# A change to a kernel

A Trainium2 kernel in Tile. Each change is traced through the code before it is run; then its result is given, and at the end why.

## The inputs

From the reference program:

~~~python
D_MODEL = 1024
BATCH = 1
SEQ = 256
DEPTH = 1
CTX_LEN = 256
GRID_W = 64
A_HEADS = 4
A_DK = 128
A_DV = 128
A_KW = A_HEADS * A_DK
A_VW = A_HEADS * A_DV
A_CHUNK = 64
B_WIDTH = 512
HYENA_ORDER = 2
HYENA_SHORT = 3
HYENA_EMB = 33
HYENA_BANDS = (HYENA_EMB - 1) // 2
HYENA_FFN = 64
HYENA_FAST_DECAY = 0.3
HYENA_SLOW_DECAY = 1.5
HYENA_TARGET = 1e-2
HYENA_SHIFT = 0.05
HYENA_L1_EPS = 1e-6
D_FF = 2816
N_MOD = 9
RMS_EPS = 1e-6
COL_V = 0
COL_FFW = COL_V + A_VW
COL_FBW = COL_FFW + A_KW
COL_Q = COL_FBW + A_KW
COL_G = COL_Q + A_KW
COL_HY = COL_G + A_VW
COL_MERGE = COL_HY + 3 * B_WIDTH
IN_COLS = COL_MERGE + 2 * D_MODEL
DEPTH_2 = 2
CHUNK = 64
SSD_HEAD_DIM = 64
SSD_WIDTH = D_MODEL // 2
SSD_HEADS = SSD_WIDTH // SSD_HEAD_DIM
SSD_GROUPS = 2
SSD_HPG = SSD_HEADS // SSD_GROUPS
SSD_STATE = 64
SSD_CONV = 4
SSD_XBC = SSD_WIDTH + 2 * SSD_GROUPS * SSD_STATE
RWKV_HEAD_DIM = 64
RWKV_WIDTH = D_MODEL // 4
RWKV_HEADS = RWKV_WIDTH // RWKV_HEAD_DIM
RWKV_DECAY_RANK = 32
def setup_inputs(seed=0):
    out = dict(first_inputs(seed))
    for name, value in second_inputs(seed + 1).items():
        if name != "x":
            out[name + "_2"] = value
    return out
def setup_inputs(seed=0):
    import zlib
    import numpy as np
    out = dict(_drawn_inputs(seed))
    spreads = {}
    factors = {'ctx': 5.38,
     'c_ctx': 4.169,
     'hgrn_lb_logits': 8.0,
     'hyena_conv_b': 4.546,
     'hyena_freq1': 3.112,
     'hyena_freq2': 4.166,
     'ssd_conv_b_2': 4.879,
     'ssd_norm_g_2': 4.275,
     'rwkv_w2_2': 3.471,
     'rwkv_a0_2': 5.182,
     'rwkv_ln_g_2': 8.0,
     'rwkv_ln_b_2': 6.212,
     'gla_b_a_2': 4.635,
     'gla_norm_g_2': 8.0,
     'moe_b_rg_2': 8.0,
     'moe_b_re_2': 5.254}
    for name, (base, spread) in spreads.items():
        noise = np.random.default_rng([zlib.crc32(name.encode()), seed]).standard_normal(out[name].shape)
        drawn = base * np.exp(spread * noise) if base else spread * noise
        out[name] = jnp.asarray(drawn.astype(out[name].dtype))
    for name, factor in factors.items():
        out[name] = (out[name] * factor).astype(out[name].dtype)
    return out
~~~

## The kernel

This version passes the check below. Parts that the changes do not touch are left out, as marked.

~~~python
import math
from contextlib import ExitStack
import numpy as np
import concourse.bass as bass
import concourse.tile as tile
from concourse import mybir
import concourse._compat as _compat
def _warn_once_fixed(msg, *args, **kwargs):
    pass
_compat.warn_once_per_call_stack = _warn_once_fixed
_compat.log.warn_once_per_call_stack = _warn_once_fixed
F32 = mybir.dt.float32
F32R = mybir.dt.float32r
I32 = mybir.dt.int32
U8 = mybir.dt.uint8
AF = mybir.ActivationFunctionType
OP = mybir.AluOpType
# ... lines 18 to 20 left out
T = 256
# ... lines 22 to 34 left out
def _pos_embed():
    q = D // 4
    om = (1.0 / (np.float32(10000.0) ** (np.arange(q, dtype=np.float32) / np.float32(q)))).astype(np.float32)
    rows = T // 64
# ... lines 39 to 45 left out
def _consts():
# ... lines 47 to 51 left out
    rows = [(2 * n + u, 1.0) for u in range(2)] + [(511 - 2 * n - u, -1.0) for u in range(2)]
# ... lines 53 to 57 left out
    tt = (np.arange(T, dtype=fp) / fp(T - 1)).astype(fp)
# ... lines 59 to 78 left out
    rows = np.arange(12)[None] * 128 + p[:, None]
# ... lines 80 to 84 left out
def _layout(inp):
# ... lines 86 to 90 left out
    vecs, off = [], 0
# ... lines 92 to 178 left out
def body(tc, I, out, dump=None, stop=99):
    nc = tc.nc
    V, S, G, PE, SP = _engines(nc)
    dump = dump or (lambda name, ap: None)
    def pool(es, name, bufs=1, space=None, side=None):
        kw = dict(space=space) if space is not None else {}
        if side:
            kw["side"] = side
        return es.enter_context(tc.tile_pool(name=name, bufs=bufs, reuse_waits="tile", **kw))
    es = ExitStack()
    with es:
# ... lines 190 to 194 left out
        split = pool(one, "split", 4)
        small = pool(one, "small", 2)
        ps = pool(one, "ps", 1, PSUM)
        ones = const.tile([128, 256], F32, name="ones")
        V.memset(ones, 1.0)
        vec = const.tile([128, I["vec"].shape[1]], F32, name="vec")
        ident = const.tile([128, 128], F32, name="ident")
# ... lines 202 to 210 left out
        eps6, eps5, eps12, eps64 = (eps[:, i:i + 1] for i in range(4))
        def vcol(name, i=0):
            o, n = VEC[name]
            return vec[:, o + i:o + i + 1]
# ... lines 215 to 251 left out
        def mod_round(r):
            pm = ps.tile([128, 512], F32, name="pm", bufs=1)
# ... lines 254 to 269 left out
            pt = ps.tile([128, 4, 4, 2], F32, name="misc", bufs=1)
# ... lines 271 to 294 left out
        def rms_scale(x):
# ... lines 296 to 301 left out
            rs = small.tile([128, 256], F32, name="rs", bufs=2)
# ... lines 303 to 319 left out
        def half_ffn(work, hx, idx, mi, between=None):
            n = 256 * len(hx)
            mg = small.tile([128, 8, 2], F32, name="mg")
            for g in range(NG):
# ... lines 324 to 330 left out
                hh = work.tile([128, 2, 512], F32R, name="hh")
                hl = work.tile([128, 2, 512], F32R, name="hl")
                for f in range(2):
                    pg = ps.tile([128, 512], F32, name="pg", bufs=2)
# ... lines 335 to 344 left out
                    p = ps.tile([128, 512], F32, name="pd", bufs=2)
# ... lines 346 to 376 left out
            p = ps.tile([128, 512], F32, name="pd", bufs=2)[:64, :256]
            PE.matmul(p, w1, zt, start=True, stop=True)
            sin_of(h1, p, hv(0), hv(1), (a, n))
            p = ps.tile([128, 512], F32, name="pd", bufs=2)[:64, :256]
# ... lines 381 to 388 left out
                    p = ps.tile([128, 512], F32, name="pg", bufs=2)
# ... lines 390 to 396 left out
                pn = ps.tile([128, 512], F32, name="pd", bufs=2)
# ... lines 398 to 415 left out
        with ExitStack() as e1:
# ... lines 417 to 419 left out
            with ExitStack() as e2:
# ... lines 421 to 429 left out
                rs = [rms_scale(x) for x in (hT, hc)]
# ... lines 431 to 445 left out
        with ExitStack() as e1:
# ... lines 447 to 488 left out
                    p = ps.tile([128, 512], F32, name="pg", bufs=2)
# ... lines 490 to 494 left out
            for c in range(2, 6):
                w = w_in(c)
                dr, hs_ = divmod(c - 2, 2)
                hh = slice(2 * hs_, 2 * hs_ + 2)
# ... lines 499 to 521 left out
                pt = ps.tile([128, 4, 128], F32, name="misc", bufs=1)
# ... lines 523 to 535 left out
            st = hgp.tile([128, 2, 4, 256], F32, name="st")
            ks = hgp.tile([128, 4, 256], F32, name="qk", bufs=4)
            V.tensor_add(ks, kx[:, 0], kx[:, 1])
            for tt in range(2):
                p = ps.tile([128, 4, 128], F32, name="pu", bufs=2)
                tk = slice(128 * tt, 128 * tt + 128)
# ... lines 542 to 544 left out
            for lv in range(8):
# ... lines 546 to 559 left out
                for tt in range(2):
                    p = ps.tile([128, 4, 128], F32, name="pu", bufs=2)
                    tk = slice(128 * tt, 128 * tt + 128)
# ... lines 563 to 577 left out
                p = ps.tile([128, 256], F32, name="pd", bufs=2)
# ... lines 579 to 603 left out
            for h in range(2):
                hh = slice(2 * h, 2 * h + 2)
# ... lines 606 to 638 left out
                    pe, po = (ps.tile([128, 512], F32, name="pd", bufs=2) for _ in range(2))
# ... lines 640 to 681 left out
                    p = ps.tile([128, 256], F32, name="pg", bufs=2)
# ... lines 683 to 687 left out
            hpool = pool(es, "hpool", side="right")
            hk = hpool.tile([128, 2, 1024], F32, name="hk")
# ... lines 690 to 700 left out
            yh, yl = ahi[:, :, 256:], alo[:, :, 256:]
# ... lines 702 to 717 left out
                    p = ps.tile([128, 256], F32, name="pd", bufs=2)
# ... lines 719 to 730 left out
        with ExitStack() as e1:
# ... lines 732 to 738 left out
            cen, rs, r2, nrm = (hp.tile([128, 256], F32, name=n) for n in ("cen", "rs2", "r2", "nrm"))
            p = sum_d(sq_w, 256)
            pc = sum_d(None, 256, lambda k: hT[:, k], "pu")
            S.activation(cen, pc[:, :256], AF.Copy)
            S.activation(rs, p[:, :256], AF.Ln, bias=eps6)
            S.activation(r2, rs, AF.Exp, scale=-1.0)
            S.activation(rs, rs, AF.Exp, scale=-0.5)
# ... lines 746 to 750 left out
            S.activation(nrm, nrm, AF.Ln, bias=eps5)
            S.activation(nrm, nrm, AF.Exp, scale=-0.5)
            V.tensor_mul(nrm, nrm, rs)
        act.close()
        one.close()
        if stop <= 3:
            tail.close()
            return
        ringa = pool(es, "ringa", 3)
        lnp = pool(es, "lnp")
        pb = pool(es, "psb", 1, PSUM)
        big = lambda: pb.tile([128, 1024], F32, name="big", bufs=2)
        bank = lambda n="pg": pb.tile([128, 512], F32, name=n, bufs=2)
        cf = const.tile([128, 536], F32, name="cf")
        SP.dma_start(cf, I["cf"])
        strict, incl, blk = cf[:, :128], cf[:, 128:256], cf[:, 256:384]
        smask = cf[:, :256].rearrange("p (u t) -> p u t", u=2)
        iota, w8 = cf[:, 384:448], cf[:, 448:456]
        rowc, lim, prs = cf[:, 456:468], cf[:, 468:516], cf[:, 516:532]
        hmask = cf[:, 532:536]
        CW = -math.exp(-0.5)
        V.tensor_sub(lvl[:, 1], lvl[:, 1], lvl[:, 0])
        cm = lnp.tile([128, 2, 6, 64], U8, name="cm")
        idc = lnp.tile([128, 64], F32, name="idc")
        for b in range(2):
# ... lines 776 to 807 stand in the diff
            mx = pool(mxs, "mx")
            vc = lambda n, i=0: vcol(f"{n}{l}", i)
            fl = lambda x: x.rearrange("p a t -> p (a t)")
            yh = mx.tile([128, 8, 256], F32R, name="yh")
            yl = mx.tile([128, 8, 256], F32R, name="yl")
            misc = mx.tile([128, 256], F32, name="miscp")
            sde = ExitStack()
            ax = pool(sde, "ax")
            ah = ax.tile([128, 8, 256], F32R, name="ah")
            al = ax.tile([128, 8, 256], F32R, name="al")
            if l == 0:
                x, nrm = hT
                for k in range(8):
                    V.scalar_tensor_tensor(x[:, k], x[:, k], vcol("ln_in_g", k), nrm, op0=OP.mult, op1=OP.mult)
                    S.activation(ah[:, k], x[:, k], AF.Identity, bias=vcol("ln_in_b", k))
                    V.scalar_tensor_tensor(al[:, k], x[:, k], vcol("ln_in_b", k), ah[:, k].bitcast(F32),
                                           op0=OP.add, op1=OP.subtract)
                    G.tensor_scalar(x[:, k], x[:, k], vcol("ln_in_b", k), None, op0=OP.add)
                dump("hn", x)
                for tt in range(2):
                    for kq in range(2):
                        p = bank("pd")
                        for k in range(4):
                            PE.transpose(p[:, 128 * k:128 * k + 128], x[:, 4 * kq + k, 128 * tt:128 * tt + 128], ident)
                        S.activation(hk[:, tt, 512 * kq:512 * kq + 512], p, AF.Copy)
                rwfree()
            else:
                for kq in range(4):
                    p = bank("pd").rearrange("p (k t) -> p k t", k=2)
                    for k in range(2):
                        for tt in range(2):
                            PE.transpose(p[:, k, 128 * tt:128 * tt + 128],
                                         hk[:, tt, 128 * (2 * kq + k):128 * (2 * kq + k) + 128], ident)
# ... lines 841 to 846 left out
            def wsp(t):
                r = []
                for h in range(2):
# ... lines 850 to 853 left out
                    for e, x in ((V, slice(0, 640)), (G, slice(640, 1024))):
                        e.tensor_tensor(lo[:, x], c[:, x], hi[:, x].bitcast(F32), op=OP.subtract)
                    r.append((hi, lo))
                return lambda o, n=128: tuple(x[:, o % 1024:o % 1024 + n] for x in r[o // 1024])
            def slot(c):
                t = ringa.tile([128, 2048], F32, name="wa")
                SP.dma_start(t, I["w_in2"][l, c])
                with ExitStack() as es_:
                    for i in last if c < 2 else ():
                        es_.enter_context(tc.issue_after(i.ins))
                    return wsp(t)
            def proj(w, j):
                p = bank("pg")[:, :256]
# ... lines 867 to 869 left out
            def y_split(t, c):
                S.activation(yh[:, c], t, AF.Copy)
                V.tensor_sub(yl[:, c], t, yh[:, c].bitcast(F32))
            sd = pool(sde, "sd")
            gl = pool(sde, "gl")
            rwe = ExitStack()
            rw = pool(rwe, "rw", side="right")
# ... lines 877 to 879 left out
            wr = lnp.tile([128, 8, 36], F32, name="wr")
            S.dma_start(wr, I["w_r"][l])
            rb = lnp.tile([128, 36], F32, name="rb")
            wrg = lnp.tile([128, 8, 36], F32, name="wrg")
            def router_weights():
                p = bank("pd")
                o = VEC[f"sm{l}"][0] + 2
                PE.matmul(p[:, :36], vec[:36, o:o + 1].to_broadcast([36, 128]), ident[:36, :36], start=True, stop=False)
                for k in range(8):
# ... lines 889 to 894 stand in the diff
            gg_, er, kk, rwv = (rw.tile([128, 2, 256], F32, name=n) for n in ("gg_", "er", "kk", "rwv"))
            wag, wag2 = wg_[:, 0], wg_[:, 1]
            S.dma_start(wag2, I["wag2"][l])
            wa2 = gl.tile([16, 128], F32, name="wa2")
            S.dma_start(wa2, I["wa2"][l])
            rwp = {}
            def shift(p, i, o):
                S.activation(o, p, AF.Identity, scale=omu[:, i:i + 1])
                V.scalar_tensor_tensor(o[:, 1:], p[:, :255], vc("mu", i), o[:, 1:], op0=OP.mult, op1=OP.add)
# ... lines 904 to 906 left out
            def g_rw():
# ... lines 908 to 910 left out
                S.activation(misc, proj(w, 1), AF.Copy)
# ... lines 912 to 914 left out
                for n, i in (("k", 0), ("r", 1), ("v", 2)):
# ... lines 916 to 920 left out
                    if i == 0:
                        for a, b, o in ((0, 32, sg), (32, 64, ai), (64, 128, gg_)):
                            p = bank("pd").rearrange("p (j t) -> p j t", j=2)
                            for j in range(2):
                                PE.matmul(p[:, j], wag2[a:b, 128 * j:128 * j + 128], wag[a:b], start=True, stop=True)
                                if o is sg:
                                    S.activation(sg[:, j], p[:, j], AF.Sigmoid, bias=vc("w0", j))
                                elif o is ai:
                                    S.activation(ai[:, j], p[:, j], AF.Sigmoid, bias=vc("a0", j))
# ... lines 930 to 1040 left out
                for tt in range(2):
                    gs = kk[:, tt]
# ... lines 1043 to 1104 left out
            rows = sd.tile([128, 256], F32, name="rows")
            rt = sd.tile([128, 2, 128], F32, name="rt")
# ... lines 1107 to 1140 left out
            def g_sd():
# ... lines 1142 to 1175 left out
                for c in range(2):
                    py = bank("pg").rearrange("p (c t) -> p c t", c=2)
                    for hp_ in range(2 * c, 2 * c + 2):
# ... lines 1179 to 1189 left out
                        for h in range(2):
# ... lines 1191 to 1194 left out
                            xs = slice(64 * hd, 64 * hd + 64)
# ... lines 1196 to 1221 left out
            def g_gate():
                lg = gl.tile([128, 256], F32, name="kg")
# ... lines 1224 to 1241 left out
            def g_gl():
# ... lines 1243 to 1256 left out
                for tt in range(2):
                    p = bank("pg")[:, :256]
                    tk = slice(128 * tt, 128 * tt + 128)
# ... lines 1260 to 1270 left out
                for lv in range(-1, 8):
# ... lines 1272 to 1287 left out
                    if lv < 7:
# ... lines 1289 to 1292 left out
                        mk = lvl[:, 0, lv].unsqueeze(1).rearrange("p a (n u h) -> p a u n h", u=2, h=h)[:, :, 1]
                        for tt in range(2):
                            V.copy_predicated(up(sa)[:, :, 64 // h * tt:64 // h * (tt + 1)],
                                              mk.to_broadcast([128, 4, 64 // h, h]),
# ... lines 1297 to 1302 left out
                og = qx[:, 0:2]
                p = bank("pd").rearrange("p (j t) -> p j t", j=2)
                for hd in range(4):
                    j, h = divmod(hd, 2)
                    hs = slice(64 * h, 64 * h + 64)
                    c = slice(64 * hd, 64 * hd + 64)
# ... lines 1309 to 1311 left out
                S.activation(og, p, AF.Copy)
                sq = q8[:, 0:2]
                S.activation(sq, og, AF.Square)
                p = bank("pd")
                PE.matmul(p, blk, fl(sq), start=True, stop=True)
                S.activation(fl(sq), p, AF.Ln, scale=1.0 / 64, bias=eps6)
                S.activation(sq, sq, AF.Exp, scale=-0.5)
                V.tensor_mul(gg, gg, sq)
                for j in range(2):
                    V.scalar_tensor_tensor(og[:, j], og[:, j], vc("gnorm", j), gg[:, j], op0=OP.mult, op1=OP.mult)
                y_split(og, slice(6, 8))
                dump(f"yg{l}", og)
                yield
            gens = {"r": g_rw(), "s": g_sd(), "g": g_gl(), "d": g_dt(), "a": g_gate()}
# ... lines 1326 to 1350 stand in the diff
                    w = wsp(t)
                    p = [bank(("pg", "pd")[s % 2])[:, :256] for tt in range(2)]
                    for h, tt in ((0, 0), (0, 1), (1, 0), (1, 1)) if s < 3 else ((0, 0), (1, 0), (0, 1), (1, 1)):
                        tk = slice(128 * tt, 128 * tt + 128)
                        for k in range(4 * h, 4 * h + 4):
                            mm3(p[tt], (yh[:, k, tk], yl[:, k, tk]), w(256 * k, 256), k == 0, k == 7)
# ... lines 1357 to 1400 stand in the diff
            e4 = lambda x: x.rearrange("p a (g e) -> p a g e", g=4)
            o8 = lambda x: x.unsqueeze(3).to_broadcast([128, 2, 4, 8])
            ge, ee = lg[:, :, 32:], e4(lg[:, :, :32])
            def first_max(x, shape, w, name):
                mxv, km = (rt.tile(shape[:-1], F32, name=name + n) for n in "ml")
                key, oh = (rt.tile(shape, F32, name=name + n) for n in "ko")
                wide = lambda t: t.unsqueeze(len(shape) - 1).to_broadcast(shape)
                V.tensor_reduce(mxv, x, axis=AX.X, op=OP.max)
                V.tensor_tensor(key, x, wide(mxv), op=OP.is_equal)
                V.tensor_tensor(key, key, w, op=OP.mult)
                V.tensor_reduce(km, key, axis=AX.X, op=OP.max)
                V.tensor_tensor(oh, key, wide(km), op=OP.is_equal)
                return mxv, oh
            w48 = w8.unsqueeze(1).unsqueeze(1).to_broadcast([128, 2, 4, 8])
            m1, oh1 = first_max(ee, [128, 2, 4, 8], w48, "e1")
            gm, ohg = first_max(ge, [128, 2, 4], w8[:, 4:].unsqueeze(1).to_broadcast([128, 2, 4]), "g")
            e2 = t48("e2")
            V.scalar_tensor_tensor(e2, oh1, -1e30, ee, op0=OP.mult, op1=OP.add)
            m2, oh2 = first_max(e2, [128, 2, 4, 8], w48, "e2")
            sm = rt.tile([128, 2, 32], F32, name="sm_")
            o12 = t48("o12")
            V.tensor_add(o12, oh1, oh2)
            V.tensor_tensor(e4(sm), o12, o8(ohg), op=OP.mult)
            p = bank("pd")
            PE.matmul(p[:, :32], strict, sm[:, 0], start=True, stop=True)
            PE.matmul(p[:, 32:64], ones[:, :128], sm[:, 0], start=True, stop=False)
            PE.matmul(p[:, 32:64], strict, sm[:, 1], start=False, stop=True)
            pm = mp.tile([128, 2, 32], F32, name="pm")
            V.scalar_tensor_tensor(pm, p[:, :64].rearrange("p (a e) -> p a e", a=2), 1.0, sm, op0=OP.add, op1=OP.mult)
            gt = mp.tile([128, 2, 32], F32, name="gt")
            key = mp.tile([128, 48], F32, name="key")
            novf = mp.tile([128, 1], I32, name="novf")
            def gates():
                gx_, d4 = t4("gx"), t4("d4")
                gw, dd, g1, g2 = sc("gw"), sc("dd"), sc("g1"), sc("g2")
                V.tensor_tensor(gx_, ge, gm.unsqueeze(2).to_broadcast([128, 2, 4]), op=OP.subtract)
                S.activation(gx_, gx_, AF.Exp)
                V.tensor_sub(d4, m2, m1)
                V.tensor_mul(d4, d4, ohg)
                V.tensor_reduce(dd, d4, axis=AX.X, op=OP.add)
                S.activation(dd, dd, AF.Exp)
# ... lines 1442 to 1446 left out
                for o, w in ((oh1, g1), (oh2, g2)):
                    V.tensor_tensor(o, o, w.unsqueeze(3).to_broadcast([128, 2, 4, 8]), op=OP.mult)
                V.tensor_add(o12, oh1, oh2)
                V.tensor_tensor(e4(gt), o12, o8(ohg), op=OP.mult)
                p2 = bank("pd")
                for tt in range(2):
                    PE.matmul(p2[:, :32], ones[:, :128], sm[:, tt], start=tt == 0, stop=tt == 1)
                c16 = rt.tile([128, 16, 1], F32, name="c16")
                V.tensor_reduce(c16, p2[:, :32].rearrange("p (a e) -> p a e", e=2), axis=AX.X, op=OP.max)
                fl48 = rt.tile([128, 48], F32, name="fl48")
                V.tensor_tensor(fl48.rearrange("p (r a) -> p r a", r=3),
                                c16.rearrange("p a o -> p o a").to_broadcast([128, 3, 16]),
                                lim.rearrange("p (r a) -> p r a", r=3), op=OP.is_gt)
# ... lines 1460 to 1574 stand in the diff
                                        m16.to_broadcast([128, 2, 16]), op=OP.mult)
                        V.tensor_reduce(dst[:, tt], tp, axis=AX.X, op=OP.add)
                V.tensor_scalar(pp.rearrange("p a e o -> p (a e o)"), pp.rearrange("p a e o -> p (a e o)"), off[:, 0],
                                None, op0=OP.subtract)
# ... lines 1579 to 1585 stand in the diff
                    t = slot_tile(rings, f"d{c % 9}")
                    G.indirect_dma_start(out=t, out_offset=None, in_=moe_rows,
# ... lines 1588 to 1601 stand in the diff
            dump(f"mix{l}", hk)
            if stop <= 4 + 2 * l:
                m[0].close()
                return
            last = moe(l, *m)
            if stop <= 5 + 2 * l:
                return
TABLES = {"natural_log_exp_and_others": (AF.Ln, AF.Exp), "sigmoid_and_others": (AF.Sigmoid, AF.Tanh),
          "exp_and_others": (AF.Exp, AF.Tanh)}
def _tables(nc):
    cur = nc.cur_bb.bb.instructions
    known = {f for t in TABLES.values() for f in t}
    for block in nc.main_func.blocks:
        ins = block.instructions
        fs = [(i, x.func) for i, x in enumerate(ins)
              if getattr(x, "func", None) in known | {AF.Silu, AF.Sin}]
        put, on, j = [], (), 0
        for j, (i, f) in enumerate(fs):
            if f in on:
                continue
            run = lambda t: next((m for m, (_, g) in enumerate(fs[j:]) if g not in t), len(fs))
            name = max(TABLES, key=lambda n: run(TABLES[n]))
            on = TABLES[name] if f in known else ()
            if on:
                put.append((i, name))
        for i, name in reversed(put):
            nc.scalar.preload_act_table_set(name)
            ins.insert(i, cur.pop())
def build(nc, arrays, dumps=None, stop=99, only=None):
    I = {}
    for k, v in arrays.items():
        I[k] = nc.dram_tensor(f"in_{k}_dram", v.shape, mybir.dt.from_np(v.dtype), kind="ExternalInput").ap()
    out = nc.dram_tensor("out_0_dram", (1, 256, 1024), F32, kind="ExternalOutput").ap()
    def dump(name, ap):
        if dumps is None or (only and name not in only):
            return
        o = nc.dram_tensor("dump_" + name, tuple(ap.shape), F32, kind="ExternalOutput").ap()
        dumps.append(name)
        nc.sync.dma_start(o, ap)
# ... lines 1641 to 1652 left out
~~~

## The check

Each version is built for the chip and then run in the instruction-level simulator with its race detector on. The run must end, and the outputs must be finite and agree with the reference within bounds. A version can fail by a data race, a semaphore race, a deadlock, NaN or inf, wrong values, a read of memory that it has not written, or a refusal by the build. The simulator fills memory that was never written with NaN and refuses most reads of bytes that still belong to an earlier tile. Tile gives a tile its slot at its first write; tiles of one tag take their slots in the order in which the code first writes them, while other ready work may be reordered; a deadlock over slots is found when the kernel is built. The race detector takes semaphore waits and drains, with what follows from them, as order. Queue order serves between TensorE's matmuls and transposes, except in the row-tile case below; on another engine it does not order a compute instruction's write after an earlier compute instruction's read, whatever the distance. It also counts as data races, when nothing orders them, two engines on one PSUM bank and 32-partition quadrant, reads included; two matmuls from different row tiles of one tiling mode into one bank and quadrant; and two Pool instructions in which different Q7 cores both read or both write the same 16 partitions, the cores being counted from each operand's start partition. A wait on an engine's compute instruction covers its earlier compute instructions. Most reads of SBUF or PSUM bytes last written under another tensor's name are refused, padding included.

## Change 1, to the kernel above

~~~diff
--- before.py
+++ after.py
@@ -776,32 +776,34 @@
             r = slice(64 * b, 64 * b + 64)
             G.tensor_copy(cm[r], lvl[r, :, :6, r])
             G.tensor_copy(idc[r], ident[r, r])
+        def stats(x):
+            st = lnp.tile([128, 4, 6], F32, name="lnst", bufs=2)
+            mv = lnp.tile([128, 4], F32, name="lnmv", bufs=2)
+            for c in range(4):
+                V.bn_stats(st[:, c], x[:, 256 * c:256 * c + 256])
+            V.bn_aggr(mv[:, :2], st.rearrange("p c s -> p (c s)"))
+            S.activation(mv[:, 2:3], mv[:, 1:2], AF.Ln, bias=eps5)
+            return mv, S.activation(mv[:, 2:3], mv[:, 2:3], AF.Exp, scale=-0.5)
         def norm(x, o, gb=None):
             for tt in range(2):
-                st = lnp.tile([128, 4, 6], F32, name="lnst", bufs=2)
-                mv = lnp.tile([128, 4], F32, name="lnmv", bufs=2)
-                for c in range(4):
-                    V.bn_stats(st[:, c], x[:, tt, 256 * c:256 * c + 256])
-                V.bn_aggr(mv[:, :2], st.rearrange("p c s -> p (c s)"))
-                S.activation(mv[:, 2:3], mv[:, 1:2], AF.Ln, bias=eps5)
-                ia = S.activation(mv[:, 2:3], mv[:, 2:3], AF.Exp, scale=-0.5)
+                mv, ia = stats(x[tt])
                 if gb is None:
-                    iv = V.tensor_scalar(o[:, tt], x[:, tt], mv[:, 0:1], mv[:, 2:3], op0=OP.subtract, op1=OP.mult)
+                    iv = V.tensor_scalar(o[:, tt], x[tt], mv[:, 0:1], mv[:, 2:3], op0=OP.subtract, op1=OP.mult)
                 else:
-                    V.scalar_tensor_tensor(x[:, tt], x[:, tt], mv[:, 0:1], gb[0], op0=OP.subtract, op1=OP.mult)
-                    iv = V.scalar_tensor_tensor(o[:, tt], x[:, tt], mv[:, 2:3], gb[1], op0=OP.mult, op1=OP.add)
+                    V.scalar_tensor_tensor(o[:, tt], x[tt], mv[:, 0:1], gb[0], op0=OP.subtract, op1=OP.mult)
+                    iv = V.scalar_tensor_tensor(o[:, tt], o[:, tt], mv[:, 2:3], gb[1], op0=OP.mult, op1=OP.add)
+                if gb is not None:
+                    SP.dma_start(out[0, 128 * tt:128 * tt + 128], o[:, tt])
             return ia, iv
         def lnrow(t, l, i):
             r = I["lnrow"]
             SP.dma_start(t, bass.AP(tensor=r.tensor, offset=r.offset + (4 * l + i) * 1024, ap=[[0, 128], [1, 1024]]))
             return t
-        RINGS = ("d8 a b0 b1 b2 b3 d7 d6 d5 b4 d4 d3 d2 d1 d0 a a c0 e0").split()
-        ROUND = RINGS[:12] + ["h"] + RINGS[12:]
-        ring_of = lambda i: RINGS[i] if i < len(RINGS) else ROUND[(i - len(RINGS)) % len(ROUND)]
+        RINGS = ("d8 a b0 b1 b2 b3 d7 d6 d5 b4 d4 d3 d2 d1 d0 a a c0 c1 c2 c3 m0").split()
         def slots(es_, name, n, **kw):
             return {f"{name}{i}": pool(es_, f"ring{name}{i}", 1, **kw) for i in range(n)}
         def slot_tile(rs, n):
-            return rs[n].tile([128, 2048], F32, name="hk" if n == "h" else "w" + n)
+            return rs[n].tile([128, 2048], F32, name="w" + n)
         def mixer(l, hT, rwfree, last):
             mxs = ExitStack()
             sp_ = pool(mxs, "split4", 3)
@@ -889,6 +891,11 @@
                     PE.matmul(p[:, :36], vcol(f"ln1_b{l}", k).to_broadcast([128, 128]), wr[:, k], start=False, stop=k == 7)
                 S.activation(rb, p[:, :36], AF.Copy)
                 V.tensor_tensor(wrg, wr, vcols(f"ln1_g{l}").unsqueeze(2).to_broadcast([128, 8, 36]), op=OP.mult)
+                p = bank("pd")
+                for k in range(8):
+                    PE.matmul(p[:, :36], ones[:, :128], wrg[:, k], start=k == 0, stop=k == 7)
+                V.scalar_tensor_tensor(wrg, p[:, :36].unsqueeze(1).to_broadcast([128, 8, 36]), -1.0 / 1024, wrg,
+                                       op0=OP.mult, op1=OP.add)
             omu = rw.tile([128, 7], F32, name="omu")
             V.tensor_scalar(omu, vcols(f"mu{l}"), -1.0, 1.0, op0=OP.mult, op1=OP.add)
             wg_ = rw.tile([128, 2, 256], F32, name="kt_")
@@ -1326,25 +1333,27 @@
             mes = ExitStack()
             def rw_done():
                 rwe.close()
-                mr = pool(mes, "mr", side="right")
-                acc = mr.tile([128, 2, 1024], F32, name="acc")
+                rs = slots(mes, "m", 1, side="right")
                 if l:
+                    t = slot_tile(rs, "m0")
                     for i, op in ((2, OP.mult), (3, OP.add)):
-                        r = lnrow(acc[:, i - 2], 0, i)
+                        r = lnrow(t[:, 1024 * (i - 2):1024 * (i - 1)], 0, i)
                         for tt in range(2):
                             for c in range(4):
                                 c = slice(256 * c, 256 * c + 256)
                                 G.tensor_tensor(hk[:, tt, c], hk[:, tt, c], r[:, c], op=op)
-                rows = [lnrow(acc[:, i], l, i) for i in range(2)]
-                return acc, rows, slots(mes, "b", 5, side="right")
+                rs.update(slots(mes, "b", 5, side="right"))
+                return rs
             done = None
             for step in ORDER + "r" + "sg" * 20:
                 if next(gens[step], "end") == "end" and step == "r" and not done:
                     done = rw_done()
-            acc, rows, rings = done
+            rings = done
             sde.close()
             rings.update(slots(mes, "d", 9, side="right"), a=ringa)
             def out_proj():
+                xT = slot_tile(rings, "m0").rearrange("p (k t) -> p k t", k=8)
+                pr_ = big()
                 for s in range(4):
                     t = slot_tile(rings, "a")
                     SP.dma_start(t, I["w_out2"][l, s])
@@ -1357,44 +1366,35 @@
                     for tt in range(2):
                         c = hk[:, tt, 256 * s:256 * s + 256]
                         V.scalar_tensor_tensor(c, c, 4 ** 0.25, p[tt], op0=OP.mult, op1=OP.add)
+                    q = big()
+                    for tt in range(2):
+                        tk = slice(128 * tt, 128 * tt + 128)
+                        for k in range(2):
+                            PE.transpose(q[:, 512 * tt + 128 * k:512 * tt + 128 * k + 128],
+                                         hk[:, tt, 256 * s + 128 * k:256 * s + 128 * k + 128], ident)
+                        i, o = q[:, 512 * tt:512 * tt + 256].rearrange("p (k t) -> p k t", k=2), xT[:, 2 * s:2 * s + 2, tk]
+                        if tt:
+                            V.tensor_copy(o, i)
+                        else:
+                            S.activation(o, i, AF.Copy)
+                        for k in (2 * s, 2 * s + 1):
+                            PE.matmul(pr_[:, 512 * tt:512 * tt + 36], xT[:, k, tk], wrg[:, k], start=k == 0, stop=k == 7)
+                return pr_
             router_weights()
-            out_proj()
+            pr_ = out_proj()
             mxs.close()
-            return mes, rings, acc, rows, wrg, rb
-        def moe(l, mes, rings, acc, rows, wrg, rb):
-            nonlocal hk
-            rings.update(slots(mes, "c", 1), h=hpool)
-            mpa = pool(mes, "mpa")
+            return mes, rings, pr_, rb
+        def moe(l, mes, rings, pr_, rb):
+            rings.update(slots(mes, "c", 4))
             mp = pool(mes, "mp")
-            norm(hk, hk)
-            kh = mpa.tile([128, 2, 1024], F32R, name="kh")
-            kl = mpa.tile([128, 2, 1024], F32R, name="kl")
+            rt = pool(mes, "rt")
+            lg = rt.tile([128, 2, 36], F32, name="lgt")
             for tt in range(2):
-                S.activation(kh[:, tt], hk[:, tt], AF.Copy)
-                V.tensor_sub(kl[:, tt], hk[:, tt], kh[:, tt].bitcast(F32))
-            rp = ExitStack()
-            mp2 = []
-            rt = pool(rp, "rt")
-            pr_ = bank("pg")
-            for tt in range(2):
-                xT = rt.tile([128, 8, 128], F32, name="xT", bufs=2)
-                for q in range(2):
-                    p = bank("pd").rearrange("p (k t) -> p k t", k=4)
-                    for k in range(4):
-                        PE.transpose(p[:, k], hk[:, tt, 128 * (4 * q + k):128 * (4 * q + k) + 128], ident)
-                    if q:
-                        V.tensor_copy(xT[:, 4 * q:4 * q + 4], p)
-                    else:
-                        S.activation(xT[:, 4 * q:4 * q + 4], p, AF.Copy)
-                for k in range(8):
-                    PE.matmul(pr_[:, 36 * tt:36 * tt + 36], xT[:, k], wrg[:, k], start=k == 0, stop=k == 7)
-            for tt in range(2):
-                G.tensor_mul(hk[:, tt], hk[:, tt], rows[0])
-                G.tensor_add(hk[:, tt], hk[:, tt], rows[1])
-            dump(f"x1{l}", hk)
-            lg = rt.tile([128, 2, 36], F32, name="lgt")
-            V.tensor_tensor(lg, pr_[:, :72].rearrange("p (a e) -> p a e", a=2), rb.unsqueeze(1).to_broadcast([128, 2, 36]),
-                            op=OP.add)
+                mv, _ = stats(hk[:, tt])
+                V.scalar_tensor_tensor(lg[:, tt], pr_[:, 512 * tt:512 * tt + 36], mv[:, 2:3], rb, op0=OP.mult, op1=OP.add)
+                V.tensor_scalar(mv[:, 3:4], mv[:, 0:1], -1.0, None, op0=OP.mult)
+                S.activation(hk[:, tt], hk[:, tt], AF.Identity, bias=mv[:, 3:4])
+                S.activation(hk[:, tt], hk[:, tt], AF.Copy, scale=mv[:, 2:3])
             t4 = lambda n: rt.tile([128, 2, 4], F32, name=n)
             t48 = lambda n: rt.tile([128, 2, 4, 8], F32, name=n)
             sc = lambda n: rt.tile([128, 2, 1], F32, name=n)
@@ -1460,115 +1460,165 @@
                 V.tensor_tensor_scan(key, ones[:, :48], fl48, 0.0, op0=OP.mult, op1=OP.add)
                 V.tensor_copy(novf, key[:, 47:48])
                 V.tensor_mul(key, key, fl48)
-                rp.close()
-                mp2.append(pool(mes, "mp2"))
-                rings.update(slots(mes, "e", 1, side="right"))
                 dump(f"gt{l}", gt)
                 dump(f"pm{l}", pm)
-            wide = lambda x, n: x.unsqueeze(3).to_broadcast([128, 2, n, 64])
+            wide = lambda x: x.unsqueeze(3).to_broadcast([128, 2, 2, 64])
             f1 = lambda x: x.rearrange("p e c -> p (e c)")
-            def gather(slots, n):
-                oh = mp.tile([128, 2, 4, 64], F32R, name="oh_")[:, :, :n]
-                V.tensor_tensor(oh, iota.unsqueeze(1).unsqueeze(1).to_broadcast([128, 2, n, 64]), wide(slots, n), op=OP.is_equal)
-                xs = mpa.tile([128, 8, 256], F32, name="xs_")
-                nk = 16 // n
-                for k0 in range(0, 8, nk):
-                    px = big().rearrange("p (k c) -> p k c", k=nk)
-                    for k in range(nk):
-                        d = slice(128 * (k0 + k), 128 * (k0 + k) + 128)
-                        for i, (x, tt) in enumerate(((kh, 0), (kl, 0), (kh, 1), (kl, 1))):
-                            PE.matmul(px[:, k], x[:, tt, d], f1(oh[:, tt]), start=i == 0, stop=i == 3)
-                    for k in range(nk):
-                        o, g_, b_ = xs[:, k0 + k, :64 * n], vcol(f"ln1_g{l}", k0 + k), vcol(f"ln1_b{l}", k0 + k)
+            acc = [big() for _ in range(2)]
+            last = None
+            def run(f, fixed=True):
+                nonlocal last
+                with tc.issue_after(last) if last is not None and fixed else ExitStack():
+                    last = f().ins
+            def tokens(slots, gate):
+                oh = mp.tile([128, 2, 2, 64], F32, name="oh_", bufs=2)
+                V.tensor_tensor(oh, iota.unsqueeze(1).unsqueeze(1).to_broadcast([128, 2, 2, 64]), wide(slots), op=OP.is_equal)
+                xs = mp.tile([128, 8, 128], F32, name="xs_")
+                def half(h):
+                    px = bank("pd").rearrange("p (k c) -> p k c", k=4)
+                    for k in range(4):
+                        c = 4 * h + k
+                        for tt in range(2):
+                            i = PE.matmul(px[:, k], hk[:, tt, 128 * c:128 * c + 128], f1(oh[:, tt]), start=tt == 0, stop=tt == 1)
+                        g_, b_ = vcol(f"ln1_g{l}", c), vcol(f"ln1_b{l}", c)
                         if k % 2:
-                            V.tensor_scalar(o, px[:, k], g_, b_, op0=OP.mult, op1=OP.add)
+                            V.tensor_scalar(xs[:, c], px[:, k], g_, b_, op0=OP.mult, op1=OP.add)
                         else:
-                            S.activation(o, px[:, k], AF.Identity, scale=g_, bias=b_)
-                return oh, xs
-            def expert_pair(oh, xs, gate, wsl, then, first=False):
-                og = mp.tile([128, 2, 2, 64], F32, name="og_")
-                G.tensor_tensor(og, oh.bitcast(F32), wide(gate, 2), op=OP.mult)
-                pgu = []
-                for m in range(2):
-                    p = bank("pg")
-                    for hf in range(2):
-                        w = [wsl(m, e, hf) for e in range(2)]
-                        for k in range(4):
-                            for e in range(2):
-                                i = PE.matmul(p[64 * e:64 * e + 64], xs[:, 4 * hf + k, 64 * e:64 * e + 64],
+                            S.activation(xs[:, c], px[:, k], AF.Identity, scale=g_, bias=b_)
+                    return i
+                def places():
+                    og = mp.tile([128, 2, 2, 64], F32, name="og_")
+                    G.tensor_tensor(og, oh, wide(gate), op=OP.mult)
+                    return og
+                return xs, half, places
+            def scatter(c, sl, yh, yl, first=False, final=True):
+                def f():
+                    for tt in range(2):
+                        o = acc[tt][:, 512 * c:512 * c + 512]
+                        PE.matmul(o, sl[:, tt], yh, start=first, stop=False)
+                        i = PE.matmul(o, sl[:, tt], yl, start=False, stop=final)
+                    return i
+                return f
+            def expert_pair(tk, wsl, late=None, nxt=lambda: None, head=(), fixed=True, first=False, final=True):
+                xs, _, places = tk
+                og = places()
+                do = lambda f: run(f, fixed)
+                pgu = [bank("pg"), bank("pg")]
+                def gate_up(m, hf):
+                    w = [wsl(m, e, hf) for e in range(2)]
+                    for k in range(4):
+                        for e in range(2):
+                            i = PE.matmul(pgu[m][64 * e:64 * e + 64], xs[:, 4 * hf + k, 64 * e:64 * e + 64],
                                           w[e][:, 512 * k:512 * k + 512], start=hf + k == 0, stop=hf + k == 4)
-                    pgu.append(p)
-                with tc.issue_after(i.ins):
-                    nxt = then()
-                pt = bank("pd").rearrange("p (a t) -> p a t", a=4)
-                for tt in range(2):
-                    PE.transpose(pt[:, tt], f1(og[:, tt]), ident)
+                    return i
+                for hf in range(2):
+                    if head:
+                        do(lambda: head(hf))
+                    do(lambda: gate_up(0, hf))
+                hh = mp.tile([128, 512], F32, name="hh_")
+                S.activation(hh, pgu[0], AF.Silu)
+                for hf in range(2):
+                    do(lambda: gate_up(1, hf))
+                V.tensor_mul(hh, hh, pgu[1])
+                if late:
+                    do(late)
+                ph = bank("pg").rearrange("p (a t) -> p a t", a=4)
+                def turn_hidden():
+                    for f in range(4):
+                        i = PE.transpose(ph[:, f], hh[:, 128 * f:128 * f + 128], ident)
+                    return i
+                do(turn_hidden)
+                ht = mp.tile([128, 512], F32, name="hh_").rearrange("p (f t) -> p f t", f=4)
+                V.tensor_copy(ht[:, :2], ph[:, :2])
+                S.activation(ht[:, 2:], ph[:, 2:], AF.Copy)
+                pt = bank("pg").rearrange("p (a t) -> p a t", a=4)
+                def turn_slots():
+                    for tt in range(2):
+                        i = PE.transpose(pt[:, tt], f1(og[:, tt]), ident)
+                    return i
+                do(turn_slots)
+                nx = nxt()
+                if nx:
+                    for h in range(2):
+                        do(lambda: nx[1](h))
                 gs = mp.tile([128, 1], F32, name="gs_")
                 sl = mp.tile([128, 2, 128], F32R, name="sl_")
                 V.tensor_reduce(gs, pt[:, :2].rearrange("p a t -> p (a t)"), axis=AX.X, op=OP.add)
                 V.tensor_scalar(sl, pt[:, :2], 0.0, None, op0=OP.is_gt)
-                hh = mp2[0].tile([128, 512], F32, name="hh_")
-                S.activation(hh, pgu[0], AF.Silu)
-                V.tensor_mul(hh, hh, pgu[1])
-                p = bank("pd").rearrange("p (a t) -> p a t", a=4)
-                for f in range(4):
-                    PE.transpose(p[:, f], hh[:, 128 * f:128 * f + 128], ident)
-                ht = mp2[0].tile([128, 512], F32, name="hh_").rearrange("p (f t) -> p f t", f=4)
-                V.tensor_copy(ht, p)
-                p = big()
-                for c in range(2):
+                pd = []
+                def down(c):
+                    p = bank("pd")
                     w = [wsl(2, e, c) for e in range(2)]
-                    cs_ = slice(512 * c, 512 * c + 512)
                     for f in range(4):
                         for e in range(2):
-                            PE.matmul(p[64 * e:64 * e + 64, cs_], ht[:, f, 64 * e:64 * e + 64],
-                                      w[e][:, 512 * f:512 * f + 512], start=f == 0, stop=f == 3)
-                for c in range(2):
-                    cs_ = slice(512 * c, 512 * c + 512)
-                    yh = mp2[0].tile([128, 512], F32R, name="yh_")
-                    yl = mp2[0].tile([128, 512], F32R, name="yl_")
-                    S.activation(yh, p[:, cs_], AF.Copy, scale=gs)
-                    V.scalar_tensor_tensor(yl, p[:, cs_], gs, yh.bitcast(F32), op0=OP.mult, op1=OP.subtract)
-                    for tt in range(2):
-                        p_ = bank("pd")
-                        PE.matmul(p_, sl[:, tt], yh, start=True, stop=False)
-                        PE.matmul(p_, sl[:, tt], yl, start=False, stop=True)
-                        if first:
-                            V.scalar_tensor_tensor(acc[:, tt, cs_], hk[:, tt, cs_], 4 ** 0.25, p_, op0=OP.mult, op1=OP.add)
-                        else:
-                            V.tensor_add(acc[:, tt, cs_], acc[:, tt, cs_], p_)
-                return nxt
-            ox = gather(pm[:, :, :4], 4)
+                            i = PE.matmul(p[64 * e:64 * e + 64], ht[:, f, 64 * e:64 * e + 64],
+                                          w[e][:, 512 * f:512 * f + 512], start=f == 0, stop=f == 3)
+                    pd.append(p)
+                    return i
+                def leave(c):
+                    yh = mp.tile([128, 512], F32R, name="yh_")
+                    yl = mp.tile([128, 512], F32R, name="yl_")
+                    S.activation(yh, pd[c], AF.Copy, scale=gs)
+                    V.scalar_tensor_tensor(yl, pd[c], gs, yh.bitcast(F32), op0=OP.mult, op1=OP.subtract)
+                    return scatter(c, sl, yh, yl, first, final)
+                do(lambda: down(0))
+                now = leave(0)
+                do(lambda: down(1))
+                do(now)
+                return leave(1), nx
+            cnt = 0
+            def next_slot():
+                nonlocal cnt
+                cnt += 1
+                return slot_tile(rings, RINGS[(cnt - 1) % len(RINGS)])
+            tk = tokens(pm[:, :, :2], gt[:, :, :2])
             gates()
+            late = None
             for pr in range(16):
+                e2_ = slice(2 * pr + 2, 2 * pr + 4)
                 def wsl(m, e, hf):
-                    t = slot_tile(rings, ring_of(12 * pr + 4 * m + 2 * hf + e))
+                    t = next_slot()
                     SP.dma_start(t, I["moe"][l, 2 * pr + e, m, hf])
                     return t
-                j, e0 = pr % 2, 2 * pr
-                more = lambda: gather(pm[:, :, e0 + 2:e0 + 6], 4) if j and pr < 15 else None
-                ox = expert_pair(ox[0][:, :, 2 * j:2 * j + 2], ox[1][:, :, 128 * j:128 * j + 128],
-                                 gt[:, :, e0:e0 + 2], wsl, more, pr == 0) or ox
+                late, nx = expert_pair(tk, wsl, late, lambda: tokens(pm[:, :, e2_], gt[:, :, e2_]) if pr < 15 else None,
+                                       () if pr else tk[1], True, pr == 0, pr == 15)
+                tk = nx
+                if pr == 1:
+                    t, u = next_slot(), next_slot().rearrange("p (a d) -> p a d", a=2)
+                    rows = [lnrow(t[:, 1024 * i:1024 * i + 1024], l, i) for i in range(2)]
+                    for tt in range(2):
+                        G.tensor_mul(u[:, tt], hk[:, tt], rows[0])
+                        G.tensor_add(u[:, tt], u[:, tt], rows[1])
+                        S.activation(u[:, tt], u[:, tt], AF.Copy, scale=4 ** 0.25)
+                if pr == 3:
+                    def residual():
+                        for tt in range(2):
+                            for c in range(2):
+                                c = slice(512 * c, 512 * c + 512)
+                                i = PE.matmul(acc[tt][:, c], ident, u[:, tt, c], start=False, stop=False)
+                        return i
+                    run(residual)
+            run(late)
             if l:
                 t = slot_tile(rings, "b0")
                 rows = [lnrow(t[:, 1024 * i:1024 * i + 1024], l, 2 + i) for i in range(2)]
-            ctr = mp2[0].tile([128, 1], F32, name="ctr")
+            ctr = mp.tile([128, 1], F32, name="ctr")
             V.memset(ctr, 0.0)
             moe_rows = I["moe"].rearrange("l e m h p f -> (l e m h p) f")
             n = nc.values_load(novf[0:1, 0:1], min_val=0, max_val=12)
             with tc.For_i(0, n) as _:
                 V.tensor_scalar(ctr, ctr, 1.0, None, op0=OP.add)
-                s48 = mp2[0].tile([128, 3, 16], F32, name="s48")
+                s48 = mp.tile([128, 3, 16], F32, name="s48")
                 V.tensor_scalar(s48.rearrange("p r a -> p (r a)"), key, ctr, None, op0=OP.is_equal)
-                off = mp2[0].tile([128, 1, 1], F32, name="off")
-                t48 = mp2[0].tile([128, 48], F32, name="t48")
+                off = mp.tile([128, 1, 1], F32, name="off")
+                t48 = mp.tile([128, 48], F32, name="t48")
                 V.tensor_mul(t48, s48.rearrange("p r a -> p (r a)"), lim)
                 V.tensor_reduce(off[:, 0], t48, axis=AX.X, op=OP.add)
-                m16 = mp2[0].tile([128, 1, 16], F32, name="m16")
+                m16 = mp.tile([128, 1, 16], F32, name="m16")
                 V.tensor_add(m16[:, 0], s48[:, 0], s48[:, 1])
                 V.tensor_add(m16[:, 0], m16[:, 0], s48[:, 2])
-                tp = mp2[0].tile([128, 2, 16], F32, name="tp")
-                pp, gp = mp2[0].tile([128, 2, 2, 1], F32, name="pp"), mp2[0].tile([128, 2, 2, 1], F32, name="gp")
+                tp = mp.tile([128, 2, 16], F32, name="tp")
+                pp, gp = mp.tile([128, 2, 2, 1], F32, name="pp"), mp.tile([128, 2, 2, 1], F32, name="gp")
                 for src, dst in ((pm, pp), (gt, gp)):
                     for tt in range(2):
                         V.tensor_tensor(tp, src[:, tt].rearrange("p (a e) -> p e a", e=2),
@@ -1579,7 +1629,7 @@
                 V.tensor_mul(tp[:, 0], m16[:, 0], prs)
                 V.tensor_reduce(off[:, 0], tp[:, 0], axis=AX.X, op=OP.add)
                 V.tensor_scalar(off[:, 0], off[:, 0], 1536.0, float(l * 32 * 768), op0=OP.mult, op1=OP.add)
-                ri = mp2[0].tile([128, 12], I32, name="ri")
+                ri = mp.tile([128, 12], I32, name="ri")
                 V.tensor_scalar(ri, rowc, off[:, 0], None, op0=OP.add)
                 def wsl2(m, e, hf):
                     c = (3 * e + m) * 2 + hf
@@ -1588,14 +1638,11 @@
                                          in_offset=bass.IndirectOffsetOnAxis(ap=ri[:, c:c + 1], axis=0))
                     return t
                 one_ = lambda x: x.rearrange("p a e o -> p a (e o)")
-                expert_pair(*gather(one_(pp), 2), one_(gp), wsl2, lambda: None)
-            hk = hpool.tile([128, 2, 1024], F32, name="hk")
-            last = norm(acc, hk, rows if l else None)
-            if l == 1:
-                for tt in range(2):
-                    SP.dma_start(out[0, 128 * tt:128 * tt + 128], hk[:, tt])
+                tk = tokens(one_(pp), one_(gp))
+                expert_pair(tk, wsl2, None, lambda: None, tk[1], False)[0]()
+            end = norm(acc, hk, rows if l else None)
             mes.close()
-            return last
+            return end
         last = ()
         for l in range(2):
             m = mixer(l, (hT, nrm), tail.close, last)
~~~

### Trace

1. The diff, hunk by hunk.
   - `stats(x)` is split out of `norm`. `norm` takes an indexable `x[tt]`, writes `o`, and sends `out` by DMA when `gb` is given.
   - `RINGS` becomes 22 names, with `c1 c2 c3 m0` added and `h`, `e0`, `ROUND` and `ring_of` dropped.
   - `router_weights` subtracts a column mean from `wrg` through a `pd` bank.
   - `rw_done` makes slot `m0` instead of `acc`; for `l` it holds the two rows there.
   - `out_proj` takes `xT` in `m0` and `pr_`, `q` in tag `big`, doing transposes and router matmuls.
   - `moe` centres and scales `hk` in place and builds `lg` from `pr_`.
   - `acc` becomes two `big` PSUM tiles. `tokens`, `scatter`, `run`, a new `expert_pair` and `next_slot` appear, with a residual matmul at pair 3.
   - The overflow loop moves from `mp2` to `mp`, and the final `norm(acc, hk, ...)` reads PSUM.

2. `stats` and `norm`. `bn_stats` reads `x[:, 256 * c:256 * c + 256]`, from SBUF `hk` or PSUM `acc`, and VectorE may read both. `V.scalar_tensor_tensor(o[:, tt], x[tt], mv[:, 0:1], gb[0], ...)` has one PSUM tensor input and one SBUF row. The Trainium skill's PSUM page allows at most one PSUM tensor input, so this is legal. `mv[:, 3:4]` is written by `V.tensor_scalar` before the Identity bias reads it.

3. Router algebra. Logits were `((x - mean) * rstd) @ W`. Now `x @ W'` is scaled by `mv[:, 2:3]`, where `W'` is `wrg` minus its sum over all 1024 rows divided by 1024. The ones matmul sums 128 partitions and eight `k`. Since the columns of `W'` sum to zero, the mean term vanishes. The algebra holds, and `rb` is added by the same instruction.

4. `out_proj` PSUM. `big` has two slots of two banks; `pg` and `pd` take two banks each, eight in all. `q` of s=0 is first written before `pr_`, then `pr_` takes the other slot. Does `q` of s=1 wait on `pr_`? Slots come from a free pool, and `q` of s=0 is free after its two evacuations, so no. The router sums for tt 0 and 1 lie at columns 0 and 512, which are separate banks. Each has one `start` at k=0 and runs to k=7, so neither clears the other's bits. `q`'s ScalarE read is in its first bank and its VectorE read in its second.

5. `m0` for l=1. Rows `t` are written by DMA and read by GpSimd. `xT` is a later tile of the same tag, first written after those readers release it. All of `t`'s readers are traced earlier, so that wait can be met.

6. `acc`. Both tiles need both `big` slots. `pr_` is last read by the `lg` instructions, traced before the first scatter. Each `(tt, c)` is one bank. Pair 0's `c=0` scatter and its late `c=1` scatter start with `start=first`; later ones add. The late one runs in pair 1, so both columns are opened before the residual at pair 3. The 4^0.25 factor sits on `u`, matching the old `acc` formula.

7. Single-buffer tags in `expert_pair`. `hh_` is used twice: `ht` waits for the transposes of `hh`, which come first. `yh_` of `leave(1)` is requested after `do(now)`, and `leave(0)` of the next pair after `late`. `sl_` of the next pair also comes after `late`. `xs_` of the next pair is written after all the `gate_up` reads. `pg` goes gate, up, `ph`, `pt`, each replaced after a traced reader. These waits all point backwards.

8. `ph` is read by VectorE in `ph[:, :2]` and by ScalarE in `ph[:, 2:]`, one bank and the same quadrants. Is that a collision? Tile serialises two engines on one bank of a tensor, so an order exists.

9. Weight ring by hand. `RINGS` by index: 0 d8, 1 a, 2 b0, 3 b1, 4 b2, 5 b3, 6 d7, 7 d6, 8 d5, 9 b4, 10 d4, 11 d3, 12 d2, 13 d1, 14 d0, 15 a, 16 a, 17 c0, 18 c1, 19 c2, 20 c3, 21 m0. `gate_up` runs for two `m` and two `hf` with two `e`, which is 8 slots; `down` takes 4 more. So a pair takes 12.
   - Pair 0: counts 0 to 11.
   - Pair 1: counts 12 to 23, the last two being d8 and a.
   - Then `t, u = next_slot(), next_slot()...`: count 24 is index 2, b0; count 25 is index 3, b1.
   - Pair 2: counts 26 to 37, indices 4 to 15, clear of b0 and b1.
   - Pair 3: counts 38 to 49, indices 16 to 21, then 0 to 5. Count 46 is b0 and count 47 is b1.

10. Count 47 is the tenth slot of pair 3. Slots one to eight are gate and up; nine and ten are `down(0)` with e=0 and e=1. So `down(0)`'s second weight tile is `wb1`, in a pool made by `pool(es_, f"ring{name}{i}", 1, **kw)`, with one slot. Is `u` free by then? `u` is written by GpSimd and ScalarE after pair 1. Its last reader is `PE.matmul(acc[tt][:, c], ident, u[:, tt, c], ...)`, inside `if pr == 3:` and traced after `expert_pair` of pair 3 returns. So `u` still owns b1 when the weight tile asks for it.

11. Could the scheduler hoist the residual ahead of the load? `run(residual)` uses `fixed=True`, so `tc.issue_after(last)` puts it behind `last`. That is pair 3's `now` scatter, itself chained after `do(lambda: down(1))` and `do(lambda: down(0))`. `down(0)` reads the b1 weights. The load waits for the release of `u`, the release waits for the residual, the residual is held behind `down(0)`, and `down(0)` waits for the load. The accumulation into the same `acc` banks also orders it after `now`. Nothing breaks the circle. Index 2 (b0) closes: the readers of `t` are GpSimd multiplies and adds traced after pair 1.

12. Overflow loop. `expert_pair(tk, wsl2, None, lambda: None, tk[1], False)[0]()` maps to head and `fixed=False`, with `first` False. `start=False` adds onto set bits. No further slot fault shows there. Space falls by `kh`, `kl`, half of `xs_`, `acc` and `e0`, and gains three `c` slots and `m0`, so no overflow is evident.

13. Weighing. The cycle on b1 does not depend on the schedule: one slot, an owner whose last read lies behind the consumer of the next tile. It arises in layer 0 while slots are assigned, before any value is computed. Operand legality and the sums otherwise hold. The forecast is a slot deadlock found at build.

Verdict before the run: it deadlocks (chance of passing: 4 in 100).

### Result

The version deadlocked.

~~~text
DeadlockException: Deadlock detected!
Tile wb1_11275 (needed by I-11276, InstDMACopy from kernel.py::1581) is waiting for a slot of tag 'wb1' (without tag= or offset=, a tile's tag is its name) of pool 'ringb1' (bufs=1); all of that tag's slots are held by wb1_11019.
Tile wb0_11497 (needed by I-11498, InstDMACopy from kernel.py::1581) is waiting for a slot of tag 'wb0' (without tag= or offset=, a tile's tag is its name) of pool 'ringb0' (bufs=1); all of that tag's slots are held by wb0_11273.
Tile wb2_11559 (needed by I-11560, InstDMACopy from kernel.py::1581) is waiting for a slot of tag 'wb2' (without tag= or offset=, a tile's tag is its name) of pool 'ringb2' (bufs=1); all of that tag's slots are held by wb2_11290.
Tile wb3_11561 (needed by I-11562, InstDMACopy from kernel.py::1581) is waiting for a slot of tag 'wb3' (without tag= or offset=, a tile's tag is its name) of pool 'ringb3' (bufs=1); all of that tag's slots are held by wb3_11292.
Tile wd7_11576 (needed by I-11577, InstDMACopy from kernel.py::1581) is waiting for a slot of tag 'wd7' (without tag= or offset=, a tile's tag is its name) of pool 'ringd7' (bufs=1); all of that tag's slots are held by wd7_11318.
Tile wd6_11578 (needed by I-11579, InstDMACopy from kernel.py::1581) is waiting for a slot of tag 'wd6' (without tag= or offset=, a tile's tag is its name) of pool 'ringd6' (bufs=1); all of that tag's slots are held by wd6_11320.
Tile wd5_11600 (needed by I-11601, InstDMACopy from kernel.py::1581) is waiting for a slot of tag 'wd5' (without tag= or offset=, a tile's tag is its name) of pool 'ringd5' (bufs=1); all of that tag's slots are held by wd5_11330.
Tile wb4_11602 (needed by I-11603, InstDMACopy from kernel.py::1581) is waiting for a slot of tag 'wb4' (without tag= or offset=, a tile's tag is its name) of pool 'ringb4' (bufs=1); all of that tag's slots are held by wb4_11332.
[cut]
~~~

## Trying a fix

Steps 9 to 11 found it: `wb1_11275` is pair 3's count 47, and its holder `wb1_11019` is `u`. `if pr == 3:` set this off. `u` needs its last reader before pair 3's `down(0)`; tracing the residual after pair 2 supplies that without changing the ring.

~~~diff
--- before.py
+++ after.py
@@ -1591,5 +1591,5 @@
                         G.tensor_add(u[:, tt], u[:, tt], rows[1])
                         S.activation(u[:, tt], u[:, tt], AF.Copy, scale=4 ** 0.25)
-                if pr == 3:
+                if pr == 2:
                     def residual():
                         for tt in range(2):
~~~

The residual now stands behind pair 2's `now` and ahead of pair 3's matmuls, so `u` releases b1 before count 47 needs it. Pair 2 uses indices 4 to 15, so no weight load of pair 2 waits for the slot of `u`. Both columns of `acc` were opened by pair 1. No space or count changes. The remaining risk is a second fault hidden by the build deadlock, such as a value error, since nothing after the build has run. Chance of passing: 80 in 100.

The patched version passed the check.

The run confirms that moving the residual one pair earlier removes the b1 cycle and that the whole change then passes; the patched version was not run on a chip. The patch cures the fault. It leaves only pair 2 between the making of `u` and its reading, where the change as written had placed pairs 2 and 3. Drawing `t` and `u` after pair 2 instead, with the residual kept at pair 3, is another place, untested.

## Why change 1 failed

The rule comes from the code and the message: a pool with one slot keeps it for its tile until the last reader is done, so that reader may not stand behind an instruction that needs the slot's next tile. Before the change the loop over the pairs drew ring slots for weights alone. Slot `h` did hold `hk`, but pair 0 was the last to read `hk`, and the ring first came to `h` in pair 2. The residual was taken straight from `hk` when pair 0's sums were added into `acc`, a tile outside the ring.

On a chip. The build stops while the instructions are being ordered, so no program exists and nothing reaches a chip.

The trace in hindsight. Steps 9 to 11 decided it, with the right cause, and the counts recount correctly. In `out_proj`, `pr_` is requested by `pr_ = big()` before every `q`, yet its first write follows `q`'s transposes, and Tile allots slots from a free pool. The patched version keeps these lines and passes.

To carry over. When a ring of tags also lends a slot to a tile that lives across iterations, count the ring forward to the use that needs that slot back, which with one slot is the name's next use. Check that no reader of the lent tile has to wait for an instruction that needs the new tile.
